# A change to a kernel

A Trainium2 kernel in raw Bass. Each change is traced through the code before it is run; then its result is given, and at the end why.

## The inputs

From the reference program:

~~~python
D_MODEL = 1024
BATCH = 1
SEQ = 512
DEPTH = 1
HEAD_DIM = 64
N_HEADS_MOBA = 8
N_HEADS_SWA = 8
N_KV_SWA = 2
N_HEADS = N_HEADS_MOBA + N_HEADS_SWA
MIX_WIDTH = N_HEADS * HEAD_DIM
W_MOBA = N_HEADS_MOBA * HEAD_DIM
W_SWA = N_HEADS_SWA * HEAD_DIM
W_SWA_KV = N_KV_SWA * HEAD_DIM
IN_COLS = 3 * W_MOBA + W_SWA + 2 * W_SWA_KV
IN_SPLITS = [W_MOBA, 2 * W_MOBA, 3 * W_MOBA, 3 * W_MOBA + W_SWA, 3 * W_MOBA + W_SWA + W_SWA_KV]
MOBA_BLOCK = 256
MOBA_TOPK = 3
MOBA_Q_CHUNK = 64
SWA_WINDOW = 128
SWA_BLOCK = 128
NUM_BUCKETS = 32
MAX_DISTANCE = 128
D_FF = 2816
RMS_EPS = 1e-6
FFN_RES_WEIGHT = 0.5
NEG = -1e30
kernel_name = "hymba_moba_swa_macaron_layer"
_drawn_inputs = setup_inputs
def setup_inputs(seed: int = 0) -> dict:
    key = jax.random.key(seed)
    ks = jax.random.split(key, 19)
    f32 = jnp.float32
    def gain(k, n):
        return 1.0 + 0.05 * jax.random.normal(k, (DEPTH, n), f32)
    def dense(k, fan_in, fan_out):
        return jax.random.normal(k, (DEPTH, fan_in, fan_out), f32) * fan_in ** -0.5
    return {
        "x": jax.random.normal(ks[0], (BATCH, SEQ, D_MODEL), f32),
        "ffn1_pre_g": gain(ks[1], D_MODEL),
        "ffn1_w_gate": dense(ks[2], D_MODEL, D_FF),
        "ffn1_w_up": dense(ks[3], D_MODEL, D_FF),
        "ffn1_w_down": dense(ks[4], D_FF, D_MODEL),
        "ffn1_post_g": gain(ks[5], D_MODEL),
        "mix_pre_g": gain(ks[6], D_MODEL),
        "w_in": dense(ks[7], D_MODEL, IN_COLS),
        "rel_bias": 0.5 * jax.random.normal(ks[8], (NUM_BUCKETS, N_HEADS), f32),
        "moba_out_g": gain(ks[9], W_MOBA),
        "swa_sinks": 0.5 * jax.random.normal(ks[10], (DEPTH, N_HEADS_SWA), f32),
        "swa_out_g": gain(ks[11], W_SWA),
        "w_out": dense(ks[12], MIX_WIDTH, D_MODEL),
        "mix_post_g": gain(ks[13], D_MODEL),
        "ffn2_pre_g": gain(ks[14], D_MODEL),
        "ffn2_w_gate": dense(ks[15], D_MODEL, D_FF),
        "ffn2_w_up": dense(ks[16], D_MODEL, D_FF),
        "ffn2_w_down": dense(ks[17], D_FF, D_MODEL),
        "ffn2_post_g": gain(ks[18], D_MODEL),
    }
def setup_inputs(seed=0):
    import zlib
    import numpy as np
    out = dict(_drawn_inputs(seed))
    spreads = {}
    factors = {'swa_sinks': 8.0, 'ffn2_post_g': 3.67}
    for name, (base, spread) in spreads.items():
        noise = np.random.default_rng([zlib.crc32(name.encode()), seed]).standard_normal(out[name].shape)
        drawn = base * np.exp(spread * noise) if base else spread * noise
        out[name] = __import__('jax').numpy.asarray(drawn.astype(out[name].dtype))
    for name, factor in factors.items():
        out[name] = (out[name] * factor).astype(out[name].dtype)
    return out
~~~

## The kernel

This version passes the check below. Parts that the changes do not touch are left out, as marked.

~~~python
import math
from contextlib import ExitStack
import numpy as np
import concourse.bass as bass
from concourse import mybir
ALU = mybir.AluOpType
ACT = mybir.ActivationFunctionType
F32 = mybir.dt.float32
F32R = mybir.dt.float32r
BF16 = mybir.dt.bfloat16
P = 128
D = 1024
T = 512
F = 2816
KD = D // P
NT = T // P
NF = F // P
HD = 64
W_MOBA = 512
W_SWA = 512
BUCKETS = 32
MAX_DISTANCE = 128
WINDOW = 128
EPS = 1e-6
NEG = -1e30
BIG = 3.0e38
SCALE = HD ** -0.5
RING = 4
UP1 = 0
DOWN1 = UP1 + 2 * NF
IN = DOWN1 + NF
OUT = IN + 18
UP2 = OUT + D // P
DOWN2 = UP2 + 2 * NF
PANELS = DOWN2 + NF
LEAD = 2
PAIRS = 4
UNITS = 16
DRAIN = 3
AT_SQUARE, AT_NORMALISE, AT_TURN, AT_SPLIT = (11, 12, 13, 14), (12, 14, 15, 16), (14, 16, 17, 18), (14, 17, 18, 19)
SPLIT_AT = (1, 5, 9, 13)
LAST_SPLIT_AT = (1, 3, 5, 15)
TAB = 640
def bucket_ranges():
    exact = BUCKETS // 2
    def bucket(n):
        if n < exact:
            return n
        large = exact + int(np.float32(np.log(np.float32(n) / np.float32(exact)) / np.float32(math.log(MAX_DISTANCE / exact)))
                            * np.float32(BUCKETS - exact))
        return min(large, BUCKETS - 1)
    of = [bucket(n) for n in range(T)]
    return [(of.index(b), T - of[::-1].index(b)) for b in range(BUCKETS)]
def build(nc, x, ffn1_pre_g, ffn1_w_gate, ffn1_w_up, ffn1_w_down, ffn1_post_g, mix_pre_g, w_in, rel_bias,
# ... lines 55 to 57 left out
    with ctx:
        def sb(name, shape, dt=F32, scope=ctx):
            return scope.enter_context(nc.sbuf_tensor(name, shape, dt))
        def sem(name):
            return ctx.enter_context(nc.semaphore(name))
        ps = ctx.enter_context(nc.psum_tensor("ps", [P, 8, 512], F32))
        xres = sb("xres", [P, NT, D])
        xT_hi = sb("xT_hi", [P, KD, T], F32R)
        xT_lo = sb("xT_lo", [P, KD, T], F32R)
# ... lines 67 to 73 left out
        xn = sb("xn", [P, 2, D])
        tmp = sb("tmp", [P, D])
        junk = sb("junk", [P, 2, D], BF16)
        ident = sb("ident", [P, P])
        expo = sb("expo", [P, 2])
        ssy = sb("ssy", [P, 12])
        msy = sb("msy", [P, 12])
        rsy = sb("rsy", [P, 12])
        ssx = sb("ssx", [P, 12])
        msx = sb("msx", [P, 12])
# ... lines 84 to 91 left out
        with ExitStack() as only_ffn:
            hT = sb("hT", [P, NF, T], F32, only_ffn)
            hs_hi = sb("hs_hi", [P, RING, T], F32R, only_ffn)
            hs_lo = sb("hs_lo", [P, RING, T], F32R, only_ffn)
# ... lines 96 to 111 left out
        PITCH = 24 * TAB
        scratch = nc.dram_tensor("bias_rows", (P * PITCH,), F32, kind="Internal").ap()
        skewed = scratch[P - 1:P - 1 + P * (PITCH - 1)].rearrange("(q r) -> q r", r=PITCH - 1)
        x_loaded = [sem(f"x_loaded{t}") for t in range(NT)]
        gain_a, gain_b, gain_c, gain_d = sem("gain_a"), sem("gain_b"), sem("gain_c"), sem("gain_d")
        small_loaded = sem("small_loaded")
        raw_loaded = [sem(f"raw_loaded{s}") for s in range(RING)]
        hi_ready, lo_ready, panel_used = sem("hi_ready"), sem("lo_ready"), sem("panel_used")
        silu_done, h_done = sem("silu_done"), sem("h_done")
        hs_hi_ready, hs_lo_ready = sem("hs_hi_ready"), sem("hs_lo_ready")
        y_done, ssy_done, rsy_done = sem("y_done"), sem("ssy_done"), sem("rsy_done")
        branch_done, x_ready = sem("branch_done"), sem("x_ready")
        ssx_done, rsx_done, xn_ready = sem("ssx_done"), sem("rsx_done"), sem("xn_ready")
        xT_in_psum, xT_hi_ready, xT_lo_ready = sem("xT_in_psum"), sem("xT_hi_ready"), sem("xT_lo_ready")
        const_ready, pool_step, ident_ready = sem("const_ready"), sem("pool_step"), sem("ident_ready")
        ms_done = sem("ms_done")
        rows_ready, rows_stored = sem("rows_ready"), sem("rows_stored")
        nsink_ready = sem("nsink_ready")
        ks_ready, vs_ready, vT_ready, turned_values = sem("ks_ready"), sem("vs_ready"), sem("vT_ready"), sem("turned_values")
        qs_ready, qm_ready, km_ready, vm_ready = sem("qs_ready"), sem("qm_ready"), sem("km_ready"), sem("vm_ready")
        bias_s_loaded, bias_m_loaded, sink_ready = sem("bias_s_loaded"), sem("bias_m_loaded"), sem("sink_ready")
        scores_done, logits_done, exp_done = sem("scores_done"), sem("logits_done"), sem("exp_done")
        pT_in_psum, pT_by_act, pT_by_dve = sem("pT_in_psum"), sem("pT_by_act"), sem("pT_by_dve")
        pv_done, rinv_done, att_done = sem("pv_done"), sem("rinv_done"), sem("att_done")
        ssa_done, rsa_done, an_ready = sem("ssa_done"), sem("rsa_done"), sem("an_ready")
        aT_in_psum, aT_hi_ready, aT_lo_ready = sem("aT_in_psum"), sem("aT_hi_ready"), sem("aT_lo_ready")
        out_stored = sem("out_stored")
        dve_held = sem("dve_held")
        def bank2(tok):
            return ps[:, 2 * tok:2 * tok + 2, :].rearrange("p b n -> p (b n)")
        def att_cols(h):
            return slice(W_MOBA, D) if h < NT else slice(0, W_MOBA)
        def att_bank(h):
            return 1 if h < NT else 6 + h % 2
        def unit(k):
            win, e, qt = k < 8, k // 4 % 2, k % 4
            return win, e, qt, list(range(max(qt - 1, 0), qt + 1)) if win else list(range(qt + 1))
        def lagging(i, k, lag):
            return (i, k - lag) if k >= lag else (i - 1, k - lag + UNITS)
        def has_lagging(k, lag, first):
            return k - lag < UNITS and (k >= lag or not first)
        def wait_loaded(eng, c, i=0):
            n = c // RING + i + 1
            if c % RING == 0 and c >= IN:
                n = n + (c // RING + i - IN // RING if c < UP2 else UP2 // RING - 1 - IN // RING)
            eng.wait_ge(raw_loaded[c % RING], 16 * n)
        def wait_split(eng, c, i=0):
            eng.wait_ge(hi_ready, c + 4 * i + 1)
            eng.wait_ge(lo_ready, c + 4 * i + 1)
        def stationary_weights(c):
            return [w[:, c % RING, :].rearrange("p (k f) -> p k f", f=P) for w in (w_hi, w_lo)]
        block = ctx.enter_context(nc.Block())
        def hold_here(eng, counter):
            eng.sem_inc(counter, 1)
        @block.sync
        def _(sp):
            def load_x(t):
                sp.dma_start(xres[:, t, :], x[0, t * P:(t + 1) * P, :]).then_inc(x_loaded[t], 16)
            def wait_free(c, i):
                sp.wait_ge(lo_ready, c + 4 * i - RING + 1)
            def column_panel(c, i, w, col, free=True):
                if free:
                    wait_free(c, i)
                sp.dma_start(raw[:, c % RING, :].rearrange("p (k f) -> p k f", f=P),
                             w[0, :, bass.ds(col, P)].rearrange("(k p) f -> p k f", p=P)) \
                    .then_inc(raw_loaded[c % RING], 16)
            def row_panel(c, i, w, row):
                wait_free(c, i)
                parts = 2 if c % RING == 0 and IN <= c < UP2 else 1
                for n in range(parts):
                    cols = slice(n * (D // parts), (n + 1) * (D // parts))
                    sp.dma_start(raw[:, c % RING, cols], w[0, bass.ds(row, P), cols]).then_inc(raw_loaded[c % RING], 16)
            def up_panels(base, w_gate, w_up):
                if base == 0:
                    for j in range(RING):
                        load_x(j)
                        if j % 2 == 0:
                            continue
                        for p in (j - 1, j):
                            column_panel(p, 0, (w_gate, w_up)[p % 2], p // 2 * P, free=False)
                with sp.Fori(1 if base == 0 else 0, NF // 2) as i:
                    for j in range(RING):
                        column_panel(base + j, i, (w_gate, w_up)[j % 2], (2 * i + j // 2) * P)
            def down_panels(base, w):
                for d in range(2):
                    row_panel(base + d, 0, w, d * P)
                with sp.Fori(0, (NF - 2) // RING) as i:
                    for j in range(RING):
                        row_panel(base + 2 + j, i, w, (2 + 4 * i + j) * P)
            up_panels(UP1, ffn1_w_gate, ffn1_w_up)
            down_panels(DOWN1, ffn1_w_down)
            window_q = 3 * W_MOBA
            window_kv = window_q + W_SWA
# ... lines 205 to 215 left out
            for d in range(D // P):
                row_panel(OUT + d, 0, w_out, (d + W_MOBA // P) * P % D)
            up_panels(UP2, ffn2_w_gate, ffn2_w_up)
            down_panels(DOWN2, ffn2_w_down)
            for t in range(NT):
                sp.wait_ge(x_ready, 9 + t)
                sp.dma_start(out[0, t * P:(t + 1) * P, :], xres[:, t, :]).then_inc(out_stored, 16)
            sp.wait_ge(out_stored, 16 * NT)
        @block.gpsimd
        def _(pool):
            def gain(dst, src, done, c0=0, n=D):
                pool.dma_start(dst[:, c0:c0 + n], src.to_broadcast([P, n])).then_inc(done, 16)
# ... lines 228 to 234 left out
            def inverse_rms(ss, ms, rs, done, scale):
                eps = EPS * (4 if scale == 4.0 / D else 1)
                nc.gpsimd.tensor_scalar(ms, ss, scale, eps, ALU.mult, ALU.add).then_inc(ms_done, 1)
                n_ms[0] += 1
                pool.wait_ge(ms_done, n_ms[0])
                nc.gpsimd.tensor_tensor(rs, ms, expo[:, 0:ms.shape[1]], ALU.pow).then_inc(done, 1)
            def pre(n):
                pool.wait_ge(ssx_done, n + 1)
                inverse_rms(ssx[:, n:n + 1], msx[:, n:n + 1], rsx[:, n:n + 1], rsx_done, 1.0 / D)
            def of_att(h):
                pool.wait_ge(ssa_done, h + 1)
                inverse_rms(ssa[:, h:h + 1], msa[:, h:h + 1], rsa[:, h:h + 1], rsa_done, 1.0 / W_MOBA)
            def post(m, scale):
                pool.wait_ge(ssy_done, m + 1)
                inverse_rms(ssy[:, m:m + 1], msy[:, m:m + 1], rsy[:, m:m + 1], rsy_done, scale)
            for t in range(NT):
                pre(t)
# ... lines 252 to 259 left out
            pool.wait_ge(small_loaded, 48)
            nc.gpsimd.tensor_scalar(nsink[:, :], sinks[:, :], -1.0, None, ALU.mult).then_inc(nsink_ready, 1)
            for b, (first, end) in enumerate(bucket_ranges()):
                nc.gpsimd.tensor_copy(rows[:, :, T - end:T - first],
# ... lines 264 to 274 left out
            for t in range(NT):
                post(t, 4.0 / D)
                pre(4 + t)
            pool.wait_ge(branch_done, 4)
            gain(g_b, mix_post_g, gain_b)
            pool.wait_ge(xn_ready, 8)
# ... lines 281 to 283 left out
            def step_operands(i, first):
                if not first:
                    pool.wait_ge(logits_done, 16 * i - 8)
                    pool.wait_ge(exp_done, 16 * i - 8)
# ... lines 288 to 291 left out
                for parity in range(2):
                    nc.gpsimd.tensor_copy(s_win[:, :, parity, 2 * P:2 * P + 1],
                                          nsink[:, :].rearrange("p (e h) -> p e h", e=2)[:, :, bass.ds(i, 1)]) \
                        .then_inc(sink_ready, 1)
                if not first:
                    pool.wait_ge(logits_done, 16 * i)
                pool.dma_start(bias_m[:, :, :], two_rows(i * (2 * TAB), TAB, T)).then_inc(bias_m_loaded, 16)
            def two_rows(offset, pitch, n):
                return skewed[:, bass.ds(offset, 2 * pitch)].rearrange("q (e r) -> q e r", e=2)[:, :, 0:n]
# ... lines 301 to 311 left out
        def _(pe):
            def three_passes(dst, a, b, start, stop):
                nc.tensor.matmul(dst, a[0], b[0], start=start, stop=False)
                nc.tensor.matmul(dst, a[0], b[1], start=False, stop=False)
                return nc.tensor.matmul(dst, a[1], b[0], start=False, stop=stop)
            def columns_product(c, bank, ks=range(KD), tokens=slice(0, T)):
                w = stationary_weights(c)
                for k in ks:
                    last = three_passes(ps[:, bank, tokens], [v[:, k, :] for v in w],
                                        [xT_hi[:, k, tokens], xT_lo[:, k, tokens]], k == 0, k == KD - 1)
                return last
            def first_panels(c, banks, n):
                for half in range(2):
                    pe.wait_ge(xT_hi_ready, 2 * (n + 2 * half + 2))
                    pe.wait_ge(xT_lo_ready, 2 * (n + 2 * half + 2))
                    for j in range(RING):
                        if half == 0:
                            wait_split(pe, c + j)
                        last = columns_product(c + j, banks[j], tokens=slice(T // 2 * half, T // 2 * (half + 1)))
                        if half == 1:
                            last.then_inc(panel_used, 1)
                        elif j in (0, 2):
                            transposes(n + 2 + j // 2)
            def up_tile(base, i, t):
                before = 0 if base == UP1 else NF
                pe.wait_ge(h_done, before + 2 * i + t - 1)
                for side in range(2):
                    wait_split(pe, base + 2 * t + side, i)
                    columns_product(base + 2 * t + side, 2 * side + t).then_inc(panel_used, 1)
            def up(base, n):
                first_panels(base, (0, 2, 1, 3), n)
                with pe.Fori(1, NF // 2) as i:
                    for t in range(2):
                        up_tile(base, i, t)
            def row_products(c, act_hi, act_lo, tok, start, stop, halves=(0, 1)):
                lhs = [act_hi[:, tok * P:(tok + 1) * P], act_lo[:, tok * P:(tok + 1) * P]]
                for half in halves:
                    cols = slice(512 * half, 512 * half + 512)
                    last = three_passes(ps[:, 2 * tok + half, :], lhs,
                                        [w_hi[:, c % RING, cols], w_lo[:, c % RING, cols]], start, stop)
                return last
            def down_panel(base, d, i=0, start=False):
                c = base + d
                wait_split(pe, c, i)
                n = (0 if base == DOWN1 else NF) + d + 4 * i + 1
                pe.wait_ge(hs_hi_ready, n)
                pe.wait_ge(hs_lo_ready, n)
                for tok in (2, 3, 0, 1):
                    if start and tok == 0:
                        pe.wait_ge(h_done, NF if base == DOWN1 else 2 * NF)
                    last = row_products(c, hs_hi[:, d % RING, :], hs_lo[:, d % RING, :], tok, start, False)
                last.then_inc(panel_used, 1)
            def transposes(n):
                tok = n % NT
                pe.wait_ge(xn_ready, n + 1)
                for k in range(KD):
                    last = nc.tensor.transpose(ps[:, 2 * tok + k // 4, k % 4 * P:(k % 4 + 1) * P],
                                               xn[:, n % 2, k * P:(k + 1) * P], ident[:, :])
                last.then_inc(xT_in_psum, 1)
            def last_rows(c0, acts, chain, staged=None):
                for tok in range(NT):
                    for j in range(RING):
                        if tok == 0:
                            wait_split(pe, c0 + j)
                            if staged is not None:
                                pe.wait_ge(hs_hi_ready, staged + j + 1)
                                pe.wait_ge(hs_lo_ready, staged + j + 1)
                        a_hi, a_lo = acts(j)
                        last = row_products(c0 + j, a_hi, a_lo, tok, False, j == RING - 1)
                        if tok == NT - 1:
                            last.then_inc(panel_used, 1)
                        elif j == RING - 1:
                            last.then_inc(y_done, 1)
                        if chain is not None and tok >= 2 and j == 1:
                            transposes(chain + tok - 2)
            def down(base, chain):
                for d in range(2):
                    down_panel(base, d, start=d == 0)
                with pe.Fori(0, (NF - 2) // RING - 1) as i:
                    for j in range(RING):
                        down_panel(base, 2 + j, i)
                d0 = NF - RING
                last_rows(base + d0, lambda j: (hs_hi[:, (d0 + j) % RING, :], hs_lo[:, (d0 + j) % RING, :]), chain,
                          (0 if base == DOWN1 else NF) + d0)
            pe.wait_ge(ident_ready, 1)
            for t in range(2):
                transposes(t)
            up(UP1, 0)
            down(DOWN1, 4)
            def values_to_tokens():
                for tok in range(NT):
                    last = nc.tensor.transpose(ps[:, 1, tok * P:(tok + 1) * P], vT[:, tok * P:(tok + 1) * P], ident[:, :])
                last.then_inc(turned_values, 1)
            def project(i, k, following):
                j = k // 4
                if k == 9:
                    pe.wait_ge(vT_ready, i + 2)
                    values_to_tokens()
# ... lines 410 to 423 left out
                if k % 4 == 3:
                    last.then_inc(panel_used, 1)
            def scores(i, k):
                win, e, qt, kts = unit(k)
                g = UNITS * i + k
                if k == 0:
                    pe.wait_ge(qs_ready, i + 1)
                if k == 1 and isinstance(i, int) and i == 0:
                    pe.wait_ge(qm_ready, 1)
                if k == 8:
                    pe.wait_ge(km_ready, i + 1)
                if k >= 2:
                    pe.wait_ge(logits_done, g - 1)
                elif not isinstance(i, int):
                    pe.wait_ge(logits_done, g - 1)
                elif g >= 2:
# ... lines 440 to 444 left out
            def turn(i, k, first):
                win, e, qt, kts = unit(k)
                g = UNITS * i + k
                pe.wait_ge(exp_done, g + 1)
                if k >= 2 or not first:
                    pe.wait_ge(pT_by_act if k % 2 == 0 else pT_by_dve, 8 * i + k // 2)
                for n in range(len(kts)):
                    last = nc.tensor.transpose(ps[:, 4 + k % 2, n * P:(n + 1) * P], prob[:, k % RING, n * P:(n + 1) * P],
                                               ident[:, :])
                last.then_inc(pT_in_psum, 1)
            def values(i, k, first):
                win, e, qt, kts = unit(k)
                pe.wait_ge(pT_by_act if k % 2 == 0 else pT_by_dve, 8 * i + k // 2 + 1)
                if qt == 0 and (k >= 8 or not first):
                    pe.wait_ge(att_done, 4 * i + k // 4 - 1)
                if k == 8:
                    pe.wait_ge(vm_ready, i + 1)
                v = vs if win else vm
                for n, kt in enumerate(kts):
                    last = nc.tensor.matmul(ps[:, 6 + k // 4 % 2, qt * HD:(qt + 1) * HD], pT[:, k % 2, n * P:(n + 1) * P],
                                            v[:, kt, HD * e:HD * e + HD], start=n == 0, stop=n == len(kts) - 1)
                last.then_inc(pv_done, 1)
# ... lines 467 to 485 left out
            def window_rows(d, tok, halves=(0, 1)):
                k = W_MOBA // P + d
                return row_products(OUT + d, xT_hi[:, k, :], xT_lo[:, k, :], tok, d == 0, False, halves)
            def window_output(k):
                if k in AT_TURN:
                    att_transposes(AT_TURN.index(k))
                if 15 <= k < 15 + RING:
                    d = k - 15
                    if k == 15:
                        pe.wait_ge(km_ready, PAIRS)
                        pe.wait_ge(aT_hi_ready, 1)
                        pe.wait_ge(aT_lo_ready, 1)
                    wait_split(pe, OUT + d)
                    window_rows(d, 0, (0,))
            def attention(i, first, following):
                for k in range(UNITS if following else UNITS + DRAIN):
                    if k < UNITS:
                        scores(i, k)
                    if has_lagging(k, 2, first):
                        turn(*lagging(i, k, 2), first)
                    if has_lagging(k, 3, first):
                        values(*lagging(i, k, 3), first)
                    if k < UNITS:
                        project(i, k, following)
                    if not following:
                        window_output(k)
            attention(0, True, True)
# ... lines 513 to 518 left out
            for d in range(RING):
                for tok in (1, 2):
                    if d == 0 and tok == 1:
                        pe.wait_ge(logits_done, PAIRS * UNITS)
                    elif d == 0:
# ... lines 524 to 527 left out
                    att_transposes(NT + d - 1)
            att_transposes(2 * NT - 1)
            for d in range(RING):
                if d == 0:
                    pe.wait_ge(aT_lo_ready, 2 * NT)
                window_rows(d, 3).then_inc(panel_used, 1)
            last_rows(OUT + RING, lambda j: (xT_hi[:, j, :], xT_lo[:, j, :]), 8)
            up(UP2, 8)
            down(DOWN2, None)
        @block.scalar
        def _(act):
            def split_hi(c, i=0, first=False):
                wait_loaded(act, c, i)
                if not first:
                    act.wait_ge(panel_used, c + 4 * i - RING + 1)
                nc.scalar.activation(w_hi[:, c % RING, :], raw[:, c % RING, :], ACT.Copy).then_inc(hi_ready, 1)
            squares = []
            def square_sum(src, dst, done, count):
                if len(squares) >= 2:
                    act.wait_ge(*squares[-2])
                nc.scalar.activation(junk[:, len(squares) % 2, 0:src.shape[1]], src, ACT.Square, accum_out=dst) \
                    .then_inc(done, 1)
                squares.append((done, count))
            def sum_y(m):
                if m % NT < NT - 1:
                    act.wait_ge(y_done, (NT - 1) * (m // NT) + m % NT + 1)
                else:
                    act.wait_ge(panel_used, (DOWN1 + NF, OUT + D // P, DOWN2 + NF)[m // NT])
                square_sum(bank2(m % NT), ssy[:, m:m + 1], ssy_done, m + 1)
            def sum_x(n, y=None):
                if y is not None:
                    act.wait_ge(x_ready, y + 1)
                square_sum(xres[:, n % NT, :], ssx[:, n:n + 1], ssx_done, n + 1)
            def turned_hi(n):
                tok = n % NT
                act.wait_ge(xT_in_psum, n + 1)
                for b in range(2):
                    nc.scalar.activation(xT_hi[:, 4 * b:4 * b + 4, tok * P:(tok + 1) * P],
                                         ps[:, 2 * tok + b, :].rearrange("p (k t) -> p k t", t=P), ACT.Copy) \
                        .then_inc(xT_hi_ready, 1)
            def silu(base, i, t):
                n = (0 if base == UP1 else NF) + 2 * i + t
                act.wait_ge(panel_used, base + 4 * i + 2 * t + 1)
                if not isinstance(i, int) or base == UP2:
                    act.wait_ge(h_done, n - 1)
                nc.scalar.activation(tmp[:, 512 * t:512 * t + 512], ps[:, t, :], ACT.Silu).then_inc(silu_done, 1)
            def up(base, down_base):
                for t in range(2):
                    split_hi(base + RING + t)
                    silu(base, 0, t)
                for d in range(2):
                    stage_hidden(down_base, d)
                with act.Fori(1, NF // 2) as i:
                    for t in range(2):
                        for side in range(2):
                            split_hi(base + 2 * t + side + LEAD, i)
                        silu(base, i, t)
            def stage_hidden(base, d, i=0):
                if d >= RING or not isinstance(i, int):
                    act.wait_ge(panel_used, base + d + 4 * i - RING + 1)
                act.wait_ge(h_done, (0 if base == DOWN1 else NF) + d + 4 * i + 1)
                nc.scalar.activation(hs_hi[:, d % RING, :], hT[:, bass.ds(d + 4 * i, 1), :].rearrange("p a t -> p (a t)"),
                                     ACT.Copy).then_inc(hs_hi_ready, 1)
            def down(base, chain):
                for d in range(2):
                    split_hi(base + d + LEAD)
                    stage_hidden(base, d + LEAD)
                with act.Fori(0, (NF - 2) // RING - 1) as i:
                    for j in range(RING):
                        split_hi(base + 2 + j + LEAD, i)
                        stage_hidden(base, 2 + j + LEAD, i)
                for d in range(NF - RING, NF - LEAD):
                    split_hi(base + d + LEAD)
                    stage_hidden(base, d + LEAD)
            def norms(m, n, following):
                for t in range(2):
                    sum_y(m + t)
                    sum_x(n + t, m + t)
                turned_hi(n)
                sum_y(m + 2)
                split_hi(following)
                turned_hi(n + 1)
                split_hi(following + 1)
                sum_x(n + 2, m + 2)
                sum_y(m + 3)
                split_hi(following + 2)
                turned_hi(n + 2)
                sum_x(n + 3, m + 3)
                split_hi(following + 3)
                turned_hi(n + 3)
            for t in range(0, NT, 2):
                for u in (t, t + 1):
                    act.wait_ge(x_loaded[u], 16)
                    sum_x(u)
                if t == 2:
                    split_hi(2, first=True)
                    split_hi(3, first=True)
                    turned_hi(2)
                    turned_hi(3)
                else:
                    split_hi(0, first=True)
                    turned_hi(0)
                    turned_hi(1)
                    split_hi(1, first=True)
            up(UP1, DOWN1)
            down(DOWN1, 4)
            norms(0, 4, IN)
            def evacuate(dst, wait, count, ready, bank, scale=1.0):
                act.wait_ge(wait, count)
                nc.scalar.activation(dst, ps[:, bank, :], ACT.Copy, scale=scale).then_inc(ready, 1)
            def project(i, k, following):
                at = SPLIT_AT if following else LAST_SPLIT_AT
                if k in at:
                    split_hi(IN + 4 + LEAD + at.index(k), i)
                if k == 4:
                    evacuate(km[:, :], panel_used, IN + 4 * i + 5, km_ready, 0)
                if k == 10:
                    evacuate(vm[:, :, :].rearrange("p t c -> p (t c)"), turned_values, i + 2, vm_ready, 1)
                if k == 12 and following:
                    evacuate(qs[:, :], panel_used, IN + 4 * i + 7, qs_ready, 0, SCALE)
            def exponent(i, k, first):
                win, e, qt, kts = unit(k)
                g = UNITS * i + k
                act.wait_ge(logits_done, g + 1)
                if k >= RING or not first:
                    act.wait_ge(pT_in_psum, g - RING + 1)
                if k % 4 == 0 and not first:
                    act.wait_ge(att_done, 4 * i + k // 4 - 3)
                if k == 0:
                    act.wait_ge(sink_ready, 3 * (i + 1))
                n = len(kts) * P
                src = s_win[:, e, k % 2, 2 * P - n:2 * P + 1] if win else s_moba[:, k % 2, 0:n]
                nc.scalar.activation(prob[:, k % RING, 0:n + win], src, ACT.Exp, scale=-1.0, bias=nmax[:, k:k + 1],
                                     accum_out=psumrow[:, k:k + 1]).then_inc(exp_done, 1)
            def evacuate_turned(i, k, first):
                if k % 2:
                    return
                n = len(unit(k)[3]) * P
                act.wait_ge(pT_in_psum, UNITS * i + k + 1)
                if k >= 2 or not first:
                    act.wait_ge(pv_done, UNITS * i + k - 1)
                nc.scalar.activation(pT[:, 0, 0:n], ps[:, 4, 0:n], ACT.Copy).then_inc(pT_by_act, 1)
            evacuate(ksT[:, :], panel_used, IN + 1, ks_ready, 0)
            split_hi(IN + 4)
            split_hi(IN + 5)
            evacuate(vs[:, :, :].rearrange("p t c -> p (t c)"), turned_values, 1, vs_ready, 1)
            evacuate(qs[:, :], panel_used, IN + 3, qs_ready, 2, SCALE)
            def sum_att(h):
                square_sum(att[:, h % NT, att_cols(h)], ssa[:, h:h + 1], ssa_done, h + 1)
            def att_hi(h):
                tok, k0 = h % NT, att_cols(h).start // P
                act.wait_ge(aT_in_psum, h + 1)
                nc.scalar.activation(xT_hi[:, k0:k0 + 4, tok * P:(tok + 1) * P],
                                     ps[:, att_bank(h), :].rearrange("p (k t) -> p k t", t=P), ACT.Copy) \
                    .then_inc(aT_hi_ready, 1)
            def window_output(k):
                if k in AT_SQUARE:
                    if k == AT_SQUARE[0]:
                        act.wait_ge(att_done, 4 * PAIRS - 2)
                    sum_att(AT_SQUARE.index(k))
                if k in AT_SPLIT:
                    att_hi(AT_SPLIT.index(k))
            def attention(i, first, following):
                for k in range(UNITS if following else UNITS + DRAIN):
                    if k < UNITS:
                        exponent(i, k, first)
                    if has_lagging(k, 2, first):
                        evacuate_turned(*lagging(i, k, 2), first)
                    if k < UNITS:
                        project(i, k, following)
                    if not following:
                        window_output(k)
            attention(0, True, True)
            with act.Fori(1, PAIRS - 1) as i:
                attention(i, False, True)
            attention(PAIRS - 1, False, False)
            att_hi(NT - 1)
            act.wait_ge(att_done, 4 * PAIRS)
            for t in range(NT):
                sum_att(NT + t)
            for t in range(NT):
                att_hi(NT + t)
            for d in range(RING):
                split_hi(OUT + RING + d)
            norms(4, 8, UP2)
            up(UP2, DOWN2)
            down(DOWN2, None)
            for t in range(NT):
                sum_y(8 + t)
        @block.vector
        def _(dve):
            def split_lo(c, i=0):
                dve.wait_ge(hi_ready, c + 4 * i + 1)
                nc.vector.tensor_tensor(w_lo[:, c % RING, :], raw[:, c % RING, :], w_hi[:, c % RING, :].bitcast(F32),
                                        ALU.subtract).then_inc(lo_ready, 1)
            def branch(m, g):
                dve.wait_ge(rsy_done, m + 1)
                if m % NT:
                    dve.wait_ge(x_ready, m)
                nc.vector.scalar_tensor_tensor(out=tmp[:, :], in0=bank2(m % NT), scalar=rsy[:, m:m + 1], in1=g[:, :],
                                               op0=ALU.mult, op1=ALU.mult).then_inc(branch_done, 1)
            def residual(m):
                dve.wait_ge(branch_done, m + 1)
                nc.vector.tensor_tensor(xres[:, m % NT, :], xres[:, m % NT, :], tmp[:, :], ALU.add).then_inc(x_ready, 1)
            def normalise(n, g):
                dve.wait_ge(rsx_done, n + 1)
                if n >= 2:
                    dve.wait_ge(xT_in_psum, n - 1)
                nc.vector.scalar_tensor_tensor(out=xn[:, n % 2, :], in0=xres[:, n % NT, :], scalar=rsx[:, n:n + 1],
                                               in1=g[:, :], op0=ALU.mult, op1=ALU.mult).then_inc(xn_ready, 1)
            def turned_lo(n):
                tok = n % NT
                for b in range(2):
                    dve.wait_ge(xT_hi_ready, 2 * n + b + 1)
                    span = (slice(None), slice(4 * b, 4 * b + 4), slice(tok * P, (tok + 1) * P))
                    nc.vector.tensor_tensor(xT_lo[span], ps[:, 2 * tok + b, :].rearrange("p (k t) -> p k t", t=P),
                                            xT_hi[span].bitcast(F32), ALU.subtract).then_inc(xT_lo_ready, 1)
            def hidden(base, i, t):
                n = (0 if base == UP1 else NF) + 2 * i + t
                dve.wait_ge(silu_done, n + 1)
                dve.wait_ge(panel_used, base + 4 * i + 2 * t + 2)
                nc.vector.tensor_tensor(hT[:, bass.ds(2 * i + t, 1), :].rearrange("p a t -> p (a t)"),
                                        ps[:, 2 + t, :], tmp[:, 512 * t:512 * t + 512], ALU.mult).then_inc(h_done, 1)
            def up(base, down_base):
                for t in range(2):
                    split_lo(base + RING + t)
                    hidden(base, 0, t)
                for d in range(2):
                    stage_hidden(down_base, d)
                with dve.Fori(1, NF // 2) as i:
                    for t in range(2):
                        for side in range(2):
                            split_lo(base + 2 * t + side + LEAD, i)
                        hidden(base, i, t)
            def stage_hidden(base, d, i=0):
                dve.wait_ge(hs_hi_ready, (0 if base == DOWN1 else NF) + d + 4 * i + 1)
                nc.vector.tensor_tensor(hs_lo[:, d % RING, :], hT[:, bass.ds(d + 4 * i, 1), :].rearrange("p a t -> p (a t)"),
                                        hs_hi[:, d % RING, :].bitcast(F32), ALU.subtract).then_inc(hs_lo_ready, 1)
            def down(base):
                for d in range(2):
                    split_lo(base + d + LEAD)
                    stage_hidden(base, d + LEAD)
                with dve.Fori(0, (NF - 2) // RING - 1) as i:
                    for j in range(RING):
                        split_lo(base + 2 + j + LEAD, i)
                        stage_hidden(base, 2 + j + LEAD, i)
                for d in range(NF - RING, NF - LEAD):
                    split_lo(base + d + LEAD)
                    stage_hidden(base, d + LEAD)
            def norms(m, n, g_post, g_pre, following):
                for t in range(2):
                    branch(m + t, g_post)
                    residual(m + t)
                    normalise(n + t, g_pre)
                turned_lo(n)
                branch(m + 2, g_post)
                split_lo(following)
                residual(m + 2)
                turned_lo(n + 1)
                split_lo(following + 1)
                normalise(n + 2, g_pre)
                branch(m + 3, g_post)
                residual(m + 3)
                split_lo(following + 2)
                turned_lo(n + 2)
                normalise(n + 3, g_pre)
                split_lo(following + 3)
                turned_lo(n + 3)
            dve.wait_ge(gain_a, 16)
            for t in range(0, NT, 2):
                normalise(t, g_a)
                normalise(t + 1, g_a)
                if t == 2:
                    split_lo(2)
                    split_lo(3)
                    turned_lo(2)
                    turned_lo(3)
                else:
                    split_lo(0)
                    turned_lo(0)
                    turned_lo(1)
                    split_lo(1)
            up(UP1, DOWN1)
            down(DOWN1)
            dve.wait_ge(gain_b, 16)
            dve.wait_ge(gain_c, 16)
            norms(0, 4, g_b, g_c, IN)
            def evacuate(dst, count, ready, bank, scale=1.0):
                dve.wait_ge(panel_used, count)
                nc.vector.tensor_scalar(dst, ps[:, bank, :], scale, None, ALU.mult).then_inc(ready, 1)
            def project(i, k, following):
                at = SPLIT_AT if following else LAST_SPLIT_AT
                if k in at:
                    split_lo(IN + 4 + LEAD + at.index(k), i)
                if k == 8:
                    evacuate(vT[:, :], IN + 4 * i + 6, vT_ready, 1)
            def queries(i):
                evacuate(qm[:, :], IN + 4 * i + 4, qm_ready, 1, SCALE)
            def logits(i, k, first):
                win, e, qt, kts = unit(k)
                g = UNITS * i + k
                dve.wait_ge(scores_done, g + 1)
                if k >= 2 or not first:
                    dve.wait_ge(exp_done, g - 1)
                n = len(kts) * P
# ... lines 833 to 835 left out
                if k == 8:
                    dve.wait_ge(bias_m_loaded, 16 * (i + 1))
                if not isinstance(i, int):
                    hold_here(dve, dve_held)
                nc.vector.tensor_tensor_reduce(
                    out=s_win[:, e, k % 2, 2 * P - n:2 * P] if win else s_moba[:, k % 2, 0:n],
                    in0=ps[:, 2 + k % 2, 0:n], in1=bias_s[:, e, 2 * P - n:2 * P] if win else bias_m[:, e, T - n:T],
                    scale=-1.0, scalar=nsink_now[:, e:e + 1] if win else BIG, op0=ALU.add, op1=ALU.min,
                    accum_out=nmax[:, k:k + 1]).then_inc(logits_done, 1)
            def evacuate_turned(i, k, first):
                if k % 2 == 0:
                    return
                n = len(unit(k)[3]) * P
                dve.wait_ge(pT_in_psum, UNITS * i + k + 1)
                if k >= 2 or not first:
                    dve.wait_ge(pv_done, UNITS * i + k - 1)
                nc.vector.tensor_copy(pT[:, 1, 0:n], ps[:, 5, 0:n]).then_inc(pT_by_dve, 1)
            def head_done(i, h):
                g = 4 * i + h
                win, e = h < 2, h % 2
                dve.wait_ge(pv_done, 4 * (g + 1))
                dve.wait_ge(exp_done, 4 * (g + 1))
                nc.vector.reciprocal(rinv[:, 4 * h:4 * h + 4], psumrow[:, 4 * h:4 * h + 4]).then_inc(rinv_done, 1)
                dve.wait_ge(rinv_done, g + 1)
                col = W_MOBA + (i + 4 * e) * HD if win else (2 * i + e) * HD
                nc.vector.tensor_tensor(att[:, :, bass.ds(col, HD)],
                                        ps[:, 6 + e, 0:4 * HD].rearrange("p (t c) -> p t c", c=HD),
                                        rinv[:, 4 * h:4 * h + 4].rearrange("p (t a) -> p t a", a=1)
                                        .to_broadcast([P, NT, HD]), ALU.mult).then_inc(att_done, 1)
            evacuate(vT[:, :], IN + 2, vT_ready, 1)
            evacuate(qm[:, :], IN + 4, qm_ready, 3, SCALE)
            split_lo(IN + 4)
            split_lo(IN + 5)
            def normalise_att(h):
                dve.wait_ge(rsa_done, h + 1)
                if h >= NT:
                    dve.wait_ge(aT_in_psum, h - NT + 1)
                cols = att_cols(h)
                nc.vector.scalar_tensor_tensor(out=xn[:, h % 4 // 2, h % 2 * 512:(h % 2 + 1) * 512],
                                               in0=att[:, h % NT, cols], scalar=rsa[:, h:h + 1], in1=g_a[:, cols],
                                               op0=ALU.mult, op1=ALU.mult).then_inc(an_ready, 1)
            def att_lo(h):
                tok, k0 = h % NT, att_cols(h).start // P
                dve.wait_ge(aT_hi_ready, h + 1)
                span = (slice(None), slice(k0, k0 + 4), slice(tok * P, (tok + 1) * P))
                nc.vector.tensor_tensor(xT_lo[span], ps[:, att_bank(h), :].rearrange("p (k t) -> p k t", t=P),
                                        xT_hi[span].bitcast(F32), ALU.subtract).then_inc(aT_lo_ready, 1)
            def window_output(k):
                if k in AT_NORMALISE:
                    if k == AT_NORMALISE[0]:
                        dve.wait_ge(gain_a, 48)
                    normalise_att(AT_NORMALISE.index(k))
                if k in AT_SPLIT:
                    att_lo(AT_SPLIT.index(k))
            def attention(i, first, following):
                for k in range(UNITS if following else UNITS + DRAIN):
# ... lines 892 to 895 left out
                    if k in (7, 10, 15):
                        head_done(i, (k - 6) // 4)
                    if k == 3 and not first:
                        head_done(i - 1, 3)
                    if k == 1 and not first:
                        queries(i)
                    if k < UNITS:
                        project(i, k, following)
                    if not following:
                        window_output(k)
                if not following:
                    head_done(i, 3)
            attention(0, True, True)
# ... lines 909 to 917 left out
            for d in range(RING):
                split_lo(OUT + RING + d)
            dve.wait_ge(gain_b, 32)
            dve.wait_ge(gain_c, 32)
# ... lines 922 to 928 left out
_INS = ['x', 'ffn1_pre_g', 'ffn1_w_gate', 'ffn1_w_up', 'ffn1_w_down', 'ffn1_post_g', 'mix_pre_g', 'w_in', 'rel_bias',
        'moba_out_g', 'swa_sinks', 'swa_out_g', 'w_out', 'mix_post_g', 'ffn2_pre_g', 'ffn2_w_gate', 'ffn2_w_up',
        'ffn2_w_down', 'ffn2_post_g']
_OUTS = [((1, T, D), 'float32')]
def kernel(**inputs):
# ... lines 934 to 939 left out
    for name in _INS:
        a = _np.ascontiguousarray(inputs[name])
        arrays[f"in_{name}_dram"] = a
        args.append(nc.dram_tensor(f"in_{name}_dram", a.shape, _mybir.dt.from_np(a.dtype), kind="ExternalInput").ap())
    for i, (shape, dtype) in enumerate(_OUTS):
        dt = _mybir.dt.from_np(_np.dtype(dtype))
        args.append(nc.dram_tensor(f"out_{i}_dram", shape, dt, kind="ExternalOutput").ap())
# ... lines 947 to 951 left out
~~~

## The check

Each version is built for the chip and then run in the instruction-level simulator with its race detector on. The run must end, and the outputs must be finite and agree with the reference within bounds. A version can fail by a data race, a semaphore race, a deadlock, NaN or inf, wrong values, a read of memory that it has not written, or a refusal by the build. The simulator fills memory that was never written with NaN and refuses most reads of bytes that still belong to an earlier tile.

## Change 1, to the kernel above

~~~diff
--- before.py
+++ after.py
@@ -137,6 +137,11 @@
         aT_in_psum, aT_hi_ready, aT_lo_ready = sem("aT_in_psum"), sem("aT_hi_ready"), sem("aT_lo_ready")
         out_stored = sem("out_stored")
         dve_held = sem("dve_held")
+        def wait_y(eng, m):
+            if m % NT < NT - 1:
+                eng.wait_ge(y_done, (NT - 1) * (m // NT) + m % NT + 1)
+            else:
+                eng.wait_ge(panel_used, (DOWN1 + NF, OUT + D // P, DOWN2 + NF)[m // NT])
         def bank2(tok):
             return ps[:, 2 * tok:2 * tok + 2, :].rearrange("p b n -> p (b n)")
         def att_cols(h):
@@ -382,7 +387,7 @@
                             last.then_inc(panel_used, 1)
                         elif j == RING - 1:
                             last.then_inc(y_done, 1)
-                        if chain is not None and tok >= 2 and j == 1:
+                        if chain is not None and tok >= 2 and j == 0:
                             transposes(chain + tok - 2)
             def down(base, chain):
                 for d in range(2):
@@ -549,10 +554,7 @@
                     .then_inc(done, 1)
                 squares.append((done, count))
             def sum_y(m):
-                if m % NT < NT - 1:
-                    act.wait_ge(y_done, (NT - 1) * (m // NT) + m % NT + 1)
-                else:
-                    act.wait_ge(panel_used, (DOWN1 + NF, OUT + D // P, DOWN2 + NF)[m // NT])
+                wait_y(act, m)
                 square_sum(bank2(m % NT), ssy[:, m:m + 1], ssy_done, m + 1)
             def sum_x(n, y=None):
                 if y is not None:
@@ -600,15 +602,16 @@
                     split_hi(base + d + LEAD)
                     stage_hidden(base, d + LEAD)
             def norms(m, n, following):
-                for t in range(2):
-                    sum_y(m + t)
-                    sum_x(n + t, m + t)
+                sum_y(m)
+                sum_x(n, m)
+                sum_y(m + 1)
                 turned_hi(n)
+                sum_x(n + 1, m + 1)
                 sum_y(m + 2)
                 split_hi(following)
                 turned_hi(n + 1)
+                sum_x(n + 2, m + 2)
                 split_hi(following + 1)
-                sum_x(n + 2, m + 2)
                 sum_y(m + 3)
                 split_hi(following + 2)
                 turned_hi(n + 2)
@@ -721,14 +724,15 @@
                 nc.vector.tensor_tensor(w_lo[:, c % RING, :], raw[:, c % RING, :], w_hi[:, c % RING, :].bitcast(F32),
                                         ALU.subtract).then_inc(lo_ready, 1)
             def branch(m, g):
-                dve.wait_ge(rsy_done, m + 1)
+                wait_y(dve, m)
                 if m % NT:
                     dve.wait_ge(x_ready, m)
-                nc.vector.scalar_tensor_tensor(out=tmp[:, :], in0=bank2(m % NT), scalar=rsy[:, m:m + 1], in1=g[:, :],
-                                               op0=ALU.mult, op1=ALU.mult).then_inc(branch_done, 1)
+                nc.vector.tensor_tensor(tmp[:, :], bank2(m % NT), g[:, :], ALU.mult).then_inc(branch_done, 1)
             def residual(m):
                 dve.wait_ge(branch_done, m + 1)
-                nc.vector.tensor_tensor(xres[:, m % NT, :], xres[:, m % NT, :], tmp[:, :], ALU.add).then_inc(x_ready, 1)
+                dve.wait_ge(rsy_done, m + 1)
+                nc.vector.scalar_tensor_tensor(out=xres[:, m % NT, :], in0=tmp[:, :], scalar=rsy[:, m:m + 1],
+                                               in1=xres[:, m % NT, :], op0=ALU.mult, op1=ALU.add).then_inc(x_ready, 1)
             def normalise(n, g):
                 dve.wait_ge(rsx_done, n + 1)
                 if n >= 2:
@@ -775,14 +779,16 @@
                     split_lo(base + d + LEAD)
                     stage_hidden(base, d + LEAD)
             def norms(m, n, g_post, g_pre, following):
-                for t in range(2):
-                    branch(m + t, g_post)
-                    residual(m + t)
-                    normalise(n + t, g_pre)
+                branch(m, g_post)
+                residual(m)
+                normalise(n, g_pre)
+                branch(m + 1, g_post)
+                residual(m + 1)
                 turned_lo(n)
+                normalise(n + 1, g_pre)
                 branch(m + 2, g_post)
+                residual(m + 2)
                 split_lo(following)
-                residual(m + 2)
                 turned_lo(n + 1)
                 split_lo(following + 1)
                 normalise(n + 2, g_pre)
~~~

### Trace

1. Hunks in order.
 - `wait_y` helper: moves the `y_done`/`panel_used` wait out of `sum_y` so that two engines can call it.
 - `last_rows`: `transposes(chain + tok - 2)` moves from after j=1 to after j=0. It touches banks 0-3, `xn` and `xT_in_psum`.
 - `sum_y` (Scalar): calls `wait_y(act, m)`.
 - Scalar `norms`: `sum_x(n + 1)` goes behind `turned_hi(n)`, and `sum_x(n + 2)` goes ahead of `split_hi(following + 1)`.
 - `branch` (Vector): waits on `wait_y` instead of `rsy_done`, and multiplies PSUM by `g` into `tmp`.
 - `residual`: waits on `branch_done` and `rsy_done`, then computes `tmp*rsy + xres`.
 - Vector `norms`: `turned_lo(n)` goes before `normalise(n + 1)`, and `residual(m + 2)` before `split_lo(following)`.

2. `wait_y` values. For m=0,1,2 it waits for `y_done` 1,2,3. For m=4 the value is 3*1+0+1=4; for m=8 it is 7. `last_rows` increments `y_done` for tok 0..2 on each of its three calls, so 3, 6 and 9 are the totals. For m=3,7,11 it waits for `panel_used` DOWN1+NF, OUT+8 and DOWN2+NF, which the last matmul of tok 3 brings. Only the PE increments either semaphore and nothing clears them, so the second waiter adds no semaphore race. The Trainium skill's TensorE page has matmuls complete in program order, so the count covers all earlier products of that token.

3. Does the moved transpose overwrite a bank still being read? At tok=2, j=0 the PE runs `transposes(4)`: banks 0 and 1, after `xn_ready` 5. That increment comes from `normalise(4)`, which waited for `rsx_done` 5. This traces back through `ssx_done` 5 to `sum_x(4, 0)`, which waited for `x_ready` 1. `residual(0)` raised that after `branch_done` 1 and `rsy_done` 1, and `rsy_done` needs `ssy_done` 1 from `sum_y(0)`. Both readers of banks 0-1 have finished. At tok=3, `transposes(5)` on banks 2-3 is covered by `residual(1)` in the same way.

4. Does the transpose damage the open accumulation? The group of tok 2 is in banks 4-5 and that of tok 3 in 6-7. The clear reaches only the bank written, so banks 0-3 do not disturb either sum.

5. Can the earlier transpose deadlock?
 - PE at tok=2, j=0 needs `xn_ready` n+1. Scalar supplies `sum_y(m)` and `sum_x(n, m)`, Vector supplies `branch(m)`, `residual(m)`, `normalise(n)`, and Pool runs `post` then `pre`. All need only `y_done` for tok 0, already given.
 - Scalar then does `sum_y(m+1)` (given at the end of tok 1) and `turned_hi(n)`, fed by that transpose.
 - PE at tok=3, j=0 needs `xn_ready` n+2, hence `sum_x(n+1)` and `turned_lo(n)`, neither of which needs a later PE result.
 - `sum_y(m+2)` waits for tok 2, complete by then. `split_hi(following)` needs the first freed panel, whose `then_inc(panel_used, 1)` precedes the transpose in the code.

6. Continuing the order. Scalar `turned_hi(n + 1)` is fed by the tok=3 transpose. `sum_x(n + 2, m + 2)` needs `x_ready` m+3; Vector reaches `residual(m + 2)` before `split_lo(following)`, and its `rsy_done` follows from `sum_y(m+2)`. `split_hi(following + 1)` needs tok 3, j=1, reached after the transpose. `split_lo(following + 1)` follows it. `sum_y(m+3)` and `branch(m + 3)` need the last panel count, with nothing blocked behind them. Pool's alternation `post(t)`, `pre(4 + t)` matches Scalar's order y, x, y, x. The cycle question is answered: every wait points to something earlier.

7. `tmp` reuse. `branch(m)` for m%4 of 1..3 waits for `x_ready` m, so the earlier residual has read `tmp`. For m=0 the earlier users are `silu` and `hidden`; PE passed `h_done` NF before tok 0 in `down_panel`, and `y_done` 1 follows on PE, so they finished. For m=8 the same wait uses 2*NF. For m=4, `normalise(7)` waited on `rsx_done` 8, which traces to `x_ready` 4; this closes `residual(3)`.

8. Operands. `tensor_tensor(tmp, bank2, g)` has one PSUM input, one SBUF input and SBUF output, 1024 fp32 per partition; a single PSUM tensor input is allowed on Vector. `residual` has two SBUF inputs from partition 0 and a `[P,1]` scalar. In-place `xres` uses the same element positions, and this two-source form has no 2-port mode to reorder the halves. The algebra is (y*g)*rsy + x, equal up to rounding.

9. Gains. Vector waits for `gain_b` and `gain_c` before the first `norms`. Pool reloads `g_b` only after `branch_done` 4, so no branch still reads the old gain.

10. `xn` and `junk`. `normalise(n+1)` still waits for `xT_in_psum` n before overwriting its slot. `square_sum` records (done, count) in the order issued, so `squares[-2]` still guards the right half of `junk`.

11. Two readers of one bank. `wait_y(act, 0)` and `wait_y(dve, 0)` are released by the same `y_done` 1: Scalar's Square and Vector's multiply then both read banks 0-1, with no order between them. Formerly `rsy_done` kept Vector behind Scalar. Do they conflict? No byte is written by either, so the values cannot differ through ordering, and no read-write or write-write pair arises. The Trainium skill's PSUM page, however, says that Scalar and Vector reads on one bank and quadrant collide on silicon. That is a genuine hardware hazard here. The check is the simulator's race detector; whether it reports a read against a read is not shown by the code. This is the one place left open.

12. Left out: the Vector tail and parts of attention, logits and projection. The final `branch`/`residual` calls are not printed; no guess is made about them.

13. Weighing. Ordering, counts, slots, arithmetic and operand rules close from printed lines. The riskiest new access is `branch` reading `bank2` beside `sum_y`. As a memory race it closes because both only read, and `residual`'s `rsy_done` wait stands before any PE overwrite. As a bank conflict it remains the way this could fail (B). The forecast is a pass, with that reservation.

Verdict before the run: it passes the check (chance of passing: 66 in 100).

### Result

The version failed with a data race.

~~~text
PsumBankConflict: PSUM bank conflict (core 0): Activation READ(ps) and the earlier DVE READ(ps) both use PSUM bank 0, partitions 0-31, and nothing orders them: the earlier instruction is DVE instruction #123 and engine Activation is only synchronized with DVE instructions through #122.
Prior Instruction I-4353 : DVE TensorTensor wait:S[y_done]>=1 out=[dt.float32@tmp_set:[[1024, 128], [1, 1024]]] in=[dt.float32@ps_set:[[4096, 128], [1, 1024]], dt.float32@g_b_set:[[1024, 128], [1, 1024]]] op=AluOpType.mult  update:S[branch_done]++1
Current Instruction I-3458 : ACT Activation wait:S[ssx_done]>=3 out=[dt.bfloat16@junk_set:[[2048, 128], [1, 1024]], dt.float32@ssy_set:[[12, 128], [1, 1]]] in=[dt.float32@ps_set:[[4096, 128], [1, 1024]], 0, 1, 0] func=ActivationFunctionType.Square  update:S[ssy_done]++1
~~~

## Trying a fix

Step 11 found this fault. The DVE TensorTensor after `y_done` 1 is `branch(0)`; the Activation after `ssx_done` 3 is the Square of `sum_y(0)`; bank 0 lacks their order. Waiting for `ssy_done` m+1 in `branch` supplies it for every m, keeping the multiply ahead of `rsy_done`.

~~~diff
--- before.py
+++ after.py
@@ -725,5 +725,5 @@
                                         ALU.subtract).then_inc(lo_ready, 1)
             def branch(m, g):
-                wait_y(dve, m)
+                dve.wait_ge(ssy_done, m + 1)
                 if m % NT:
                     dve.wait_ge(x_ready, m)
~~~

The Square of `sum_y(m)` raises `ssy_done` to m+1 on completion, so the multiply follows its reads of both banks, and the product wait carries over. Scalar issues `sum_y(m)` without needing `branch(m)`, so no cycle closes. Pool already waits for the same counts. The remaining risk is a second fault hidden behind this one, in the moved transpose, the reordered `norms` or the left-out Vector tail; the printed waits cover the first two. Chance of passing: 90 in 100.

The patched version passed the check.

The run confirms that `ssy_done` m+1 in `branch` removes the bank conflict and leaves no other fault that the check finds; the patched version was not run on a chip. The patch cures the fault by ordering the two reads. It gives up the overlap of Square and multiply on one token but keeps the multiply free of the `rsy_done` wait. The moved transpose and the reordered `norms` passed only together with it.

## Why change 1 failed

The rule that decides the case comes from the message and from the Trainium skill's PSUM page: two engines on one bank and quadrant conflict even when both read. Before the change, `rsy_done` came from Pool's `post`, which waits for `ssy_done`, so the Square had finished before `branch` began.

A chip would be harmed if the reads overlap: the page measures ScalarE-read with VectorE-read raising `PSUM_COLLISION` and mostly returning wrong data.

The trace in hindsight. Step 11 reached the exact pair but did not decide it. It wrote "Do they conflict? No byte is written by either", cited the PSUM page's read-with-read collision, and left open whether the checker reports it. Step 13 let a possible conflict lose to a pass. The printed code showed the missing order: the removed `rsy_done` wait was the only order of `branch(m)` behind `sum_y(m)`.

Step 13's reasoning that as a memory race it "closes because both only read" does not clear the pair on PSUM. `residual`'s `rsy_done` wait protects a later PE overwrite but comes after `branch` has read, so it orders nothing here.

Step 2's finding that a second waiter on `y_done` adds no semaphore race does not conflict with the result.

To carry over. When a change removes or replaces a wait, check that some chain of waits still orders any two engines that access the same PSUM bank and quadrant, even if both only read, because the PSUM rule is per bank and quadrant and includes read against read.
